# A change to a kernel

A Trainium2 kernel in Tile. Each change is traced through the code before it is run; then its result is given, and at the end why.

## The inputs

From the reference program:

~~~python
D_MODEL = 2048
BATCH = 1
SEQ = 512
DEPTH = 1
N_HEADS_MLA = 8
Q_LORA_RANK = 512
KV_LORA_RANK = 512
QK_NOPE_DIM = 128
QK_ROPE_DIM = 64
QK_HEAD_DIM = QK_NOPE_DIM + QK_ROPE_DIM
V_HEAD_DIM = 128
MLA_WIDTH = N_HEADS_MLA * V_HEAD_DIM
N_HEADS_SB = 8
SB_HEAD_DIM = 128
SB_WIDTH = N_HEADS_SB * SB_HEAD_DIM
D_FF = -(-8 * D_MODEL // (3 * 256)) * 256
D_IN = Q_LORA_RANK + KV_LORA_RANK + QK_ROPE_DIM + 3 * SB_WIDTH + 2 * D_MODEL
Q_BLOCK = 128
ROPE_THETA = 10000.0
EPS = 1e-6
kernel_name = "hybrid_mla_stickbreaking_gated_block"
_drawn_inputs = setup_inputs
def setup_inputs(seed: int = 0) -> dict:
    key = jax.random.key(seed)
    ks = jax.random.split(key, 24)
    f32 = jnp.float32
    def nrm(k, shape, fan_in):
        return jax.random.normal(k, shape, f32) * (fan_in ** -0.5)
    def gain(k, n):
        return 1.0 + 0.02 * jax.random.normal(k, (DEPTH, n), f32)
    x = jax.random.normal(ks[0], (BATCH, SEQ, D_MODEL), f32)
    c = jax.random.normal(ks[1], (BATCH, D_MODEL), f32)
    offset = jax.random.randint(ks[2], (BATCH, 1), 0, 1024, dtype=jnp.int32)
    positions = offset + jnp.arange(SEQ, dtype=jnp.int32)[None, :]
    return {
        "x": x,
        "c": c,
        "positions": positions,
        "w_ada": nrm(ks[3], (DEPTH, D_MODEL, 6 * D_MODEL), D_MODEL),
        "b_ada": 0.02 * jax.random.normal(ks[4], (DEPTH, 6 * D_MODEL), f32),
        "g_norm1": gain(ks[5], D_MODEL),
        "g_norm2": gain(ks[6], D_MODEL),
        "w_in": nrm(ks[7], (DEPTH, D_MODEL, D_IN), D_MODEL),
        "g_q_latent": gain(ks[8], Q_LORA_RANK),
        "g_kv_latent": gain(ks[9], KV_LORA_RANK),
        "w_uq": nrm(ks[10], (DEPTH, Q_LORA_RANK, N_HEADS_MLA * QK_HEAD_DIM), Q_LORA_RANK),
        "w_ukv": nrm(ks[11], (DEPTH, KV_LORA_RANK, N_HEADS_MLA * (QK_NOPE_DIM + V_HEAD_DIM)), KV_LORA_RANK),
        "g_q_head": gain(ks[12], QK_HEAD_DIM),
        "g_k_head": gain(ks[13], QK_HEAD_DIM),
        "w_proj_mla": nrm(ks[14], (DEPTH, MLA_WIDTH, D_MODEL), MLA_WIDTH),
        "w_proj_sb": nrm(ks[15], (DEPTH, SB_WIDTH, D_MODEL), SB_WIDTH),
        "w_out": nrm(ks[16], (DEPTH, D_MODEL, D_MODEL), D_MODEL),
        "w_ffn_in": nrm(ks[17], (DEPTH, D_MODEL, 2 * D_FF), D_MODEL),
        "w_ffn_out": nrm(ks[18], (DEPTH, D_FF, D_MODEL), D_FF),
    }
def setup_inputs(seed=0):
    import zlib
    import numpy as np
    out = dict(_drawn_inputs(seed))
    spreads = {}
    factors = {'g_norm1': 6.739,
     'g_norm2': 4.083,
     'g_q_latent': 8.0,
     'g_kv_latent': 8.0,
     'g_q_head': 8.0,
     'g_k_head': 8.0}
    for name, (base, spread) in spreads.items():
        noise = np.random.default_rng([zlib.crc32(name.encode()), seed]).standard_normal(out[name].shape)
        drawn = base * np.exp(spread * noise) if base else spread * noise
        out[name] = __import__('jax').numpy.asarray(drawn.astype(out[name].dtype))
    for name, factor in factors.items():
        out[name] = (out[name] * factor).astype(out[name].dtype)
    return out
~~~

## The kernel

This version passes the check below. Parts that the changes do not touch are left out, as marked.

~~~python
import math
from contextlib import ExitStack
import numpy as np
import concourse.bass as bass
import concourse.tile as tile
from concourse import mybir
from concourse._compat import with_exitstack
F32 = mybir.dt.float32
F32R = mybir.dt.float32r
BF16 = mybir.dt.bfloat16
I32 = mybir.dt.int32
AF = mybir.ActivationFunctionType
ALU = mybir.AluOpType
P = 128
T = 512
NT = T // P
D = 2048
KD = D // P
LAT = 512
KL = LAT // P
H = 8
DFF = 5632
FT = DFF // P
FG = FT // 4
# ... lines 25 to 61 left out
        self.tc, self.engine, self.on = tc, engine, False
# ... lines 63 to 90 left out
):
    nc = tc.nc
    vec, act, pe = Ordered(tc, nc.vector), Ordered(tc, nc.scalar), Ordered(tc, nc.tensor)
# ... lines 94 to 101 left out
    dp = ctx.enter_context(tc.tile_pool(name="dp", bufs=1, space=bass.MemoryType.DRAM))
    pp = ctx.enter_context(tc.tile_pool(name="pp", bufs=1, space=bass.MemoryType.PSUM))
    uid = [0]
    def nm(s):
        uid[0] += 1
        return f"{s}_{uid[0]}"
    def t2(name, dtype=F32, w=T):
        return tp.tile([P, w], dtype, tag="t2", name=nm(name))
    gpark = [dp.tile([P, T], F32, name=f"gpark_{g}") for g in range(NE + NF)]
    ypark = [dp.tile([P, T], F32, name=f"ypark_{g}") for g in range(H)]
    xpark = [dp.tile([P, T], F32, name=f"xpark_{g}") for g in range(KD)]
    onesw = ep.tile([P, T], F32, name="onesw")
    nc.gpsimd.memset(onesw, 1.0)
    PSB = {"mm": 3, "s": 2, "t": 2, "y": 1}
    def ps(tag, w=T):
# ... lines 117 to 123 left out
    ident = consts[:, 0:P]
# ... lines 125 to 138 left out
    vec.tensor_copy(identb, ident)
# ... lines 140 to 146 left out
    def sync_dma(dst, src):
        tc.keep_in_program_order(nc.sync.dma_start(dst, src))
    def load(src, w=2048):
        raw = rp.tile([P, w], F32, tag="raw", name=nm("raw"))
        sync_dma(raw, src)
        return raw
    def split_w(raw, a, b):
        hi = wp.tile([P, b - a], F32R, tag="whi", name=nm("whi"), bufs=3)
        lo = wp.tile([P, b - a], F32R, tag="wlo", name=nm("wlo"), bufs=3)
        act.copy(hi, raw[:, a:b])
        vec.tensor_tensor(lo, raw[:, a:b], hi.bitcast(F32), ALU.subtract)
        return hi, lo
    def split_t(src, name):
        hi = t2(name + "h", F32R)
        lo = t2(name + "l", F32R)
        act.copy(hi, src)
        vec.tensor_tensor(lo, src, hi.bitcast(F32), ALU.subtract)
# ... lines 164 to 173 left out
    def step(fn, src=None, w=0, a=0, b=0):
        steps.append((fn, src, w, a, b))
    chunk_now = [None, None]
    def fetch(s):
        fn, src, w, a, b = s
        if chunk_now[0] is not src:
            chunk_now[0], chunk_now[1] = src, load(src, w)
# ... lines 181 to 198 left out
    cb = ep.tile([P, D], F32, name="cb")
    cps = []
    ctags = ("mm", "mm", "mm", "s")
    for i in range(D // T):
        cr = t2("crow")[0:1, :]
        nc.scalar.dma_start(cr, c_d[:, i * T:(i + 1) * T])
# ... lines 205 to 210 left out
    def ada_tile(name, j, src):
        ada_part(name, j, src)
# ... lines 213 to 216 left out
    def ada_part(name, j, src):
        raw = load(src)
# ... lines 219 to 227 left out
    for k in range(KD):
        t = t2("xt")
        sync_dma(t, xT[k * P:(k + 1) * P, :])
# ... lines 231 to 241 left out
    def diag_cols(r, c0):
# ... lines 243 to 246 left out
        for part in (rh, rl):
            dg = t2("diag", F32R)
            for t in range(NT):
                vec.tensor_scalar(dg[:, t * P:(t + 1) * P], ident, part[:, t:t + 1], None, ALU.mult)
# ... lines 251 to 255 left out
    def colsum(o, sq, first=True, last=True):
        for t in range(NT):
            pe.matmul(o[:, t:t + 1], sq[:, t * P:(t + 1) * P], ones[:, 0:1],
                             start=first and t == 0, stop=last, skip_group_check=True)
    def rstd_row(o, n, between=None):
# ... lines 261 to 263 left out
        if between:
            between()
# ... lines 266 to 268 left out
        act.copy(r, o)
# ... lines 270 to 285 left out
    def norm_tile(src, rstd, gs, sh, name):
        t = t2("nt")
        vec.scalar_tensor_tensor(t, src, gs, rstd, ALU.mult, ALU.mult)
# ... lines 289 to 322 left out
    vec.on = act.on = True
# ... lines 324 to 333 left out
    for i in range(D // T):
        act.copy(cb[:, i * T:(i + 1) * T], cps[i])
# ... lines 336 to 339 left out
    def between():
        vec.scalar_tensor_tensor(ada["gs1"][:, 0:1], ada["gs1"][:, 0:1], 1.0, col(C_G1), ALU.add, ALU.mult)
        ada_part("sh1", 0, w_ada[0])
    st["rstd1"] = rstd_row(o, D, between)
    vec.tensor_tensor(xt[0], xt[0], st["rstd1"], ALU.mult)
    h = []
    def make_h(k, early=False):
# ... lines 347 to 349 left out
        if not early:
# ... lines 351 to 363 left out
    LTAG = ("t", "t", "s", "s", "mm", "mm", "mm", "y")
# ... lines 365 to 373 left out
    def lat_half():
        st["part"] = []
        for m in range(8):
            t = t2("part")
            (act.copy if m % 2 else vec.tensor_copy)(t, st["lat"][m])
# ... lines 379 to 402 left out
    def gate_mm(g, half, w, start, stop):
        if start:
            gate_part[g] = ps("mm")
        dense(gate_part[g], h, 8, 8 * half, KD, w, start=start, stop=stop)
    def gate_save_half(g):
        t = t2("gpart")
        act.copy(t, gate_part[g])
# ... lines 410 to 441 left out
        vec.on = act.on = False
# ... lines 443 to 459 left out
    def kpe_mm(half, w):
        if half == 0:
            st["kpe"] = ps("mm")
# ... lines 463 to 492 left out
    def kpe_done():
        kr_raw, kpe_sq = rope(st.pop("kpe"), col(C_GKR))
        for j in range(2):
# ... lines 496 to 498 left out
            act.copy(hi[v], kr_raw[v])
            vec.tensor_tensor(x[v], kr_raw[v], hi[v].bitcast(F32), ALU.subtract)
            act.copy(x[z], kr_raw[z])
# ... lines 502 to 507 left out
    def transposes(src, n, pt, i, pr):
        o = ps("t")
        for c in range(n):
            pe.transpose(o[:, c * P:(c + 1) * P], src[:, c * P:(c + 1) * P], ident)
        off = (i - 2 * pr) * P
        ov = o[:, 0:n * P].rearrange("p (c q) -> p c q", q=P)
        for j0 in range(0, n, 2):
# ... lines 515 to 518 left out
            act.copy(hv, ov[:, j0:j1])
# ... lines 520 to 534 left out
    def evac_v(banks):
        out = []
        for b in banks:
            hi, lo = t2("vh", F32R), t2("vl", F32R)
            act.copy(hi, b)
# ... lines 540 to 543 left out
    def gap(n=1):
        for _ in range(n):
# ... lines 546 to 584 left out
    def att_av(hd, pr):
# ... lines 586 to 589 left out
        if pr == 1:
            if hd.key[0] == "a":
                y = t2("y")
                act.copy(y, hd.y)
                nc.scalar.dma_start(ypark[hd.key[1]], y)
            else:
                y_sb[hd.key[1]] = split_t(hd.y, "yb")
            hd.y = None
    def mla_q(hd, w):
        p = ps("mm")
# ... lines 600 to 609 left out
    def mla_k(hd, w):
        p = ps("mm")
# ... lines 612 to 615 left out
    def mla_v(w, b):
        bank = ps("mm")
        for t in (2 * b, 2 * b + 1):
            for kk in range(KL):
                mm3(bank[:, (t % 2) * 256:(t % 2 + 1) * 256], sl(st["ckv"][kk], t * P, (t + 1) * P),
                    sl(w, kk * 256, (kk + 1) * 256), kk == 0, kk == KL - 1)
        return evac_v([bank])[0]
    def mla_rope_q(w):
        p = ps("mm")
        dense(p, st["cq"], KL, 0, KL, w)
        st["rps"] = p
    def mla_rope_fin():
        raw, sq = rope(st.pop("rps"), col(C_GQR))
        qr = []
        for j in range(2):
            q = t2("qr", F32R)
            v, z = halves[j], halves[1 - j]
            act.copy(q[v], raw[v])
# ... lines 634 to 637 left out
    def mla_chunk(w):
        src = w_mla[:, moff[0]:moff[0] + w]
        moff[0] += w
        return src
    src = mla_chunk(512)
    step(mla_rope_q, src, 512, 0, 512)
# ... lines 644 to 646 left out
    def gate_fill(n):
        for _ in range(n):
# ... lines 649 to 651 left out
            if st.get("fhalf", 0) == 0:
# ... lines 653 to 661 left out
    for hh in range(H):
        hd = Head()
        hd.key, hd.j = ("a", hh), hh % 2
# ... lines 665 to 667 left out
        last = hh == H - 1
# ... lines 669 to 671 left out
        else:
            sw = 1024 if last else 1536
        src = mla_chunk(sw)
# ... lines 675 to 679 left out
        step(qk, src, sw, 0, 1024)
# ... lines 681 to 684 left out
        if hd.j == 0:
# ... lines 686 to 688 left out
            step(v_part, src, sw, 1024, 2048)
        elif not last:
            step(mla_rope_q, src, sw, 1024, 1536)
# ... lines 692 to 702 left out
        else:
            gate_fill(1)
            if not last:
# ... lines 706 to 709 left out
    if st.get("fhalf", 0):
# ... lines 711 to 746 left out
    def sb_qk(hd, nme, half, w):
        if half == 0:
            st["sbp"] = ps("mm")
# ... lines 750 to 753 left out
    def sb_v(hd, c, w):
        if c == 0:
            st["vb"] = [ps("mm"), ps("mm")]
        for t in range(NT):
            for kk in range(4):
                k = 4 * c + kk
                mm3(st["vb"][t // 2][:, (t % 2) * 256:(t % 2 + 1) * 256], sl(h[k], t * P, (t + 1) * P),
                    sl(w, kk * 256, (kk + 1) * 256),
# ... lines 762 to 766 left out
    for hp in range(H // 2):
        vt = []
        for j in range(2):
            hd = Head()
            hd.key = ("b", 2 * hp + j)
# ... lines 772 to 791 left out
    def gate_get(g):
        if g in parked and g not in sgt:
            s = t2("sg")
            sync_dma(s, parked[g])
            sgt[g] = s
    y_mla = []
    def y_back(i):
        if i < H:
            y = t2("yl")
            sync_dma(y, ypark[i])
# ... lines 802 to 804 left out
    def merge(b, m, w):
# ... lines 806 to 810 left out
        p = ps("mm")
# ... lines 812 to 834 left out
    def out_half(m, half, w):
        if half == 0:
            st["xr"] = t2("xr")
            sync_dma(st["xr"], xT[m * P:(m + 1) * P, :])
            st["op"] = ps("mm")
# ... lines 840 to 875 left out
    def last_sum(th):
# ... lines 877 to 882 left out
        r = rsqrt_cols(ms, D, 2)
        st["dgh"] = t2("diag")
        for t in range(2):
            vec.tensor_scalar(st["dgh"][:, t * P:(t + 1) * P], ident, r[:, t:t + 1], None, ALU.mult)
    def last_row(th):
        o = ps("y")
        pe.matmul(o[:, 0:256], ones, st.pop("dgh")[:, 0:256], start=True, stop=True)
        act.copy(st["rstd2"][:, half_cols(th)], o[:, 0:256])
# ... lines 891 to 897 left out
        gs, sh = ada["gs2"][:, k:k + 1], ada["sh2"][:, k:k + 1]
        t = x1[k][:, c]
        vec.scalar_tensor_tensor(t, t, gs, st["rstd2"][:, c], ALU.mult, ALU.mult)
        name = ((1, 1), (1, 2), (2, 1), (2, 2))[2 * th + k // 8]
        if name != (2, 1):
            x = t2("x", F32R)
            act.activation(x[:, 0:256], t, AF.Identity, bias=sh)
            vec.scalar_tensor_tensor(x[:, 256:512], t, sh, x[:, 0:256].bitcast(F32), ALU.add, ALU.subtract)
            X[name, k % 8] = x[:, 0:256], x[:, 256:512], x
        act.activation(t, t, AF.Identity, bias=sh)
    def sums(a, b, put):
        lo, hi = slice(0, 256), slice(256, 512)
        s12, s34 = t2("s12"), t2("s34")
        vec.tensor_tensor(s12[:, lo], b[:, hi], a[:, hi], ALU.subtract)
        vec.scalar_tensor_tensor(s12[:, hi], s12[:, lo], -1.0, a[:, lo], ALU.mult, ALU.subtract)
        put(1, split_t(s12, "x12"))
        vec.tensor_tensor(s34[:, lo], a[:, lo], a[:, hi], ALU.subtract)
        vec.scalar_tensor_tensor(s34[:, hi], b[:, lo], -1.0, s12[:, hi], ALU.mult, ALU.subtract)
        put(3, split_t(s34, "x34"))
    def x_sums(j):
        def put(i, pair):
            h_, l_ = pair
            X[i, j] = h_[:, 0:256], l_[:, 0:256]
            X[i + 1, j] = h_[:, 256:512], l_[:, 256:512]
        sums(x1[j], x1[j + 8], put)
        x1[j] = x1[j + 8] = None
    def last_a(w):
        xr = t2("xr")
        sync_dma(xr, xT[LM * P:(LM + 1) * P, :])
        x1.append(xr)
        st["lw"] = [w]
        st["lp"] = [ps("mm"), ps("mm")]
        st["rstd2"] = t2("rstd")
        last_mm(0, range(0, 8))
    def last_b(w):
        st["lw"].append(w)
        ep_cm.__exit__(None, None, None)
        rp_cm.__exit__(None, None, None)
        st["rp2"] = ctx.enter_context(tc.tile_pool(name="rp2", bufs=10, reuse_waits="tile"))
        ffn_begin()
        vec.on = act.on = pe.on = True
        last_mm(0, range(8, 16))
        last_evac(0)
        last_mm(1, range(0, 5))
        last_sum(0)
        last_mm(1, range(5, 10))
        last_row(0)
        last_mm(1, range(10, 16))
        last_evac(1)
        vec.on = act.on = False
        st["lw"] = None
    step(last_a, w_out_f[LM], 2048, 0, 1024)
    step(last_b, w_out_f[LM], 2048, 1024, 2048)
    raws = {}
    BLOCK = {"11": (0, 0), "21": (1, 0), "12": (0, 1), "22": (1, 1),
             "T3": (0, 1)}
    def raw_src(key):
        stage, g, blk, j = key
        kh, col_ = BLOCK[blk]
        if stage == "b":
            q, g = g
            return (w_ff2[g * 4 + 2 * q + col_].rearrange("p (m h x) -> p m h x", m=4, h=2)[:, :, kh], False)
        kp = kh * 4 + j
        if g == 0:
            return w_ff0[kp].rearrange("p (x u c) -> p x u c", u=2, c=P)[:, :, col_], True
        src = w_ff1[(g - 1) * 8 + col_:g * 8:2, :, kp * 256:(kp + 1) * 256]
        return src.rearrange("m p x -> p m x"), False
    def raw_load(key):
        if key in raws:
            return
        r = st["rp2"].tile([P, 1024], F32, tag="raw2", name=nm("raw2"))
        src, km = raw_src(key)
        sync_dma(r.rearrange("p (a b) -> p a b", b=128 if km else 256), src)
        raws[key] = r
    def raw_add(key, onto):
        src, km = raw_src(key)
        nc.gpsimd.dma_start(raws[onto].rearrange("p (a b) -> p a b", b=128 if km else 256), src,
                            accum_op=ALU.add)
    def kmc(key, ap):
        if key[0] == "a" and key[1] == 0:
# ... lines 978 to 1015 stand in the diff
    made = {}
    cur = {"load": 0, "add": 0, "make": 0}
    pieces = []
    def add_piece(args, use):
        pieces.append(args)
        ev.append((len(pieces) - 1, use))
    def add_do(fn):
        ev.append((None, fn))
# ... lines 1024 to 1031 stand in the diff
                    piece_add(*pieces[cur["add"]])
                    cur["add"] += 1
                made[cur["make"]] = piece_make(*pieces[cur["make"]])
                cur["make"] += 1
    def run_ev():
        for i, fn in ev:
            if i is None:
                fn()
            else:
                ahead_to(i, 2, 6)
                fn(made.pop(i))
    def ffn_begin():
        ahead_to(0, 0, 3)
    def prod_mm(bank, hl, w, kk, first, last):
        wh, wl = w
        cs = slice(kk * 512, kk * 512 + 512)
        xh, xl = hl[:2]
        for t in range(2):
            mm3(bank[t], (xh[:, t * P:(t + 1) * P], xl[:, t * P:(t + 1) * P]), (wh[:, cs], wl[:, cs]),
                first, last, skip_group_check=True)
    def tb(*tags):
        return [ps(t) for t in tags]
    def ffn_in_early(g, i):
        G = groups.setdefault(g, {})
        prod = ("E1", "E2")[i]
        for j in range(KD // 4):
            def use(w, j=j):
                if i == j == 0:
                    G["A"] = tb(*(("s", "s"), ("t", "t"))[g % 2])
                for kk in range(2):
                    prod_mm(G["A"], X[PROD[prod][0], 2 * j + kk], w, kk, i == 0 and j == 0 and kk == 0,
                            i == 1 and j == KD // 4 - 1 and kk == 1)
            add_piece(("a", g, prod, j), use)
        def out():
            for t in range(2):
                x = t2(("p1", "s1")[i])
                act.activation(x, G["A"][t], (AF.Copy, AF.Silu)[i])
                if g > 0:
                    nc.gpsimd.dma_start(epark[g, i, t], x)
                else:
                    G[("p1", "s1")[i], t] = x
        add_do(out)
    def ffn_in_group(g, early):
        G = groups.setdefault(g, {})
        n = KD // 4
        def fetch_early(name):
            for t in range(2):
                G[name, t] = t2(name)
                sync_dma(G[name, t], epark[g, ("p1", "s1").index(name), t])
        def product(prod, bank, start, stop):
            def use(w, j):
                if j == 0 and start:
                    G[bank] = tb(*{"A": ("s", "s"), "B": ("t", "t"), "C": ("mm", "mm"), "D": ("mm", "y")}[bank])
                for kk in range(2):
                    prod_mm(G[bank], X[PROD[prod][0], 2 * j + kk], w, kk, start and j == 0 and kk == 0,
                            stop and j == n - 1 and kk == 1)
            for j in range(n):
                add_piece(("a", g, prod, j), lambda w, j=j: use(w, j))
        def both(fn):
            add_do(lambda: [fn(t) for t in range(2)])
        def before_d(t):
            if t == 0:
                G["D"] = tb("mm", "y")
            act.copy(G["D"][t], G["p1", t] if early else G["A"][t])
            if early:
                del G["p1", t]
        def after_p5(t):
            G["z", t] = t2("z")
            act.copy(G["z", t], G["B"][t])
        def after_p6(t):
            if t == 0:
                G["C"] = tb("mm", "mm")
            act.copy(G["C"][t], G["D"][t])
            G["u", t] = t2("u")
            act.copy(G["u", t], G["D"][t])
        def after_p3(t):
            u = G["u", t]
            vec.tensor_tensor(u, u, G["B"][t], ALU.add)
        def after_p7(t):
            z = G["z", t]
            vec.tensor_tensor(z, z, G["C"][t], ALU.add)
        def after_p2(t):
            if early:
                s = G.pop(("s1", t))
            else:
                s = t2("silu")
                act.activation(s, G["A"][t], AF.Silu)
            vec.tensor_tensor(s, s, G.pop(("u", t)), ALU.mult)
            G["a1", t] = s
        def after_p4(t):
            s = t2("silu2")
# ... lines 1123 to 1150 stand in the diff
             for g in range(1, NPRE) for i in range(2) for t in range(2)}
    apark = [dp.tile([P, 7 * T], F32, name=f"apark_{i}") for i in range(2 * FG)]
    yraw = {}
    def pk(i, a, n, part):
        return apark[i].rearrange("p (a h x) -> p a h x", h=2, x=256)[:, a:a + n, part]
    def park(i, a, pair):
        for part, t in enumerate(pair):
            nc.gpsimd.dma_start(pk(i, a, 2, part), t.bitcast(F32).rearrange("p (a x) -> p a x", a=2))
    def back(src, j, o):
        for b in range(2):
            for t in range(2):
                c = j + 2 * b
                pe.matmul(o[:, b * 256 + t * P:b * 256 + (t + 1) * P], src[t][:, c * P:(c + 1) * P], ident,
                          start=b == t == 0, stop=b == t == 1, is_transpose=True, skip_group_check=True)
    def act_back1(g):
        src = [groups[g].pop(("a1", t)) for t in range(2)]
        for j in range(2):
            o = ps(("mm", "y")[j])
            back(src, j, o)
            y = t2("y1")
            act.copy(y, o)
            park(2 * g + j, 0, split_t(y, "y1"))
            yraw[g, j] = y
    def act_back2(g):
        src = [groups[g].pop(("a2", t)) for t in range(2)]
        lo, hi = slice(0, 256), slice(256, 512)
        ss = []
        for j in range(2):
            o = ps(("mm", "y")[j])
            back(src, j, o)
            y2 = t2("y2")
            act.copy(y2, o)
            y1 = yraw.pop((g, j))
            x = t2("x22", F32R)
            act.copy(x[:, 0:256], y2[:, 256:512])
            s12, s34 = t2("s12"), t2("s34")
            vec.tensor_tensor(s12[:, lo], y2[:, hi], y2[:, lo], ALU.subtract)
            vec.scalar_tensor_tensor(s12[:, hi], s12[:, lo], -1.0, y1[:, lo], ALU.mult, ALU.subtract)
            vec.tensor_tensor(s34[:, lo], y1[:, lo], y2[:, lo], ALU.subtract)
            vec.scalar_tensor_tensor(s34[:, hi], y1[:, hi], -1.0, s12[:, hi], ALU.mult, ALU.subtract)
            vec.tensor_tensor(x[:, 256:512], y2[:, 256:512], x[:, 0:256].bitcast(F32), ALU.subtract)
            nc.gpsimd.dma_start(apark[2 * g + j].rearrange("p (a x) -> p a x", x=T)[:, 2], x.bitcast(F32))
            ss.append((s12, s34))
# ... lines 1194 to 1199 stand in the diff
    add_do(first_norms)
    def mark_banks():
        for o in tb("mm", "mm", "mm", "y"):
            pe.matmul(o, onesr, X[(1, 1), 0][2], start=True, stop=True)
    for g in range(0, NPRE, 2):
        for i in range(2):
            ffn_in_early(g, i)
            ffn_in_early(g + 1, i)
    for g in range(FG):
        ffn_in_group(g, g < NPRE)
    def at_product(n, fn):
        i = next(i for i, e in enumerate(ev) if e[0] == n)
        ev.insert(i, (None, fn))
    def second_norms(k):
        norm2(k, 1)
        norm2(k + 8, 1)
        x_sums(k)
    at_product(4, mark_banks)
    at_product(1, lambda: last_sum(1))
    at_product(2, lambda: last_row(1))
# ... lines 1220 to 1286 stand in the diff
                    add_do(lambda i=i: out_tile(q, 0, i, (1,), ("s", "t", "s", "t")[i]))
            if prod == "P1" and ci == q == 0:
# ... lines 1289 to 1311 stand in the diff
            m = 4 * (2 * q + col_) + i
            xres[m] = t2("xo")
            sync_dma(xres[m], xpark[m])
    def out_tile(q, col_, i, rows, tag):
        m = 4 * (2 * q + col_) + i
        o = ps(tag)
# ... lines 1318 to 1324 stand in the diff
        (nc.gpsimd if q == 0 or rows[-1] == 0 else nc.sync).dma_start(outT[m * P:(m + 1) * P, cs], xr[:, cs])
    for ci in range(len(CH)):
        for q in range(2):
            ffn_out_chunk(ci, q)
    run_steps()
    run_ev()
def _km(w):
    k, m = w.shape
    return w.reshape(k // P, P, m // P, P)
def _mmajor(w):
    t = _km(w)
    return np.ascontiguousarray(t.transpose(2, 1, 0, 3)).reshape(w.shape[1] // P, P, -1)
def _pack(inputs):
    a = {k: np.asarray(v) for k, v in inputs.items()}
    f = {}
    f["xT"] = np.ascontiguousarray(a["x"][0].T)
    f["pos"] = np.ascontiguousarray(a["positions"].reshape(1, T))
    colsT = lambda v: v.reshape(-1, P).T
    gq, gk = a["g_q_head"][0], a["g_k_head"][0]
    dup = lambda v: np.concatenate([v, v])[:, None]
    f["cols"] = np.ascontiguousarray(np.concatenate([
        colsT(a["b_ada"][0]), colsT(a["g_norm1"][0]), colsT(a["g_norm2"][0]),
        colsT(a["g_q_latent"][0]), colsT(a["g_kv_latent"][0]),
        gq[:128, None], gk[:128, None], dup(gq[128:]), dup(gk[128:])], axis=1))
    f["consts"] = _consts()
    f["c"] = np.ascontiguousarray(a["c"].reshape(1, D))
    f["w_ada"] = np.ascontiguousarray(a["w_ada"][0].T).reshape(6 * KD, P, D)
    wi = a["w_in"][0]
    lat = _km(wi[:, :8 * P]).reshape(8, 2, P, 8, P)
    f["w_lat"] = np.ascontiguousarray(lat.transpose(0, 2, 1, 3, 4)).reshape(8, P, 2048)
    kpe = wi[:, 1024:1088]
    f["w_kpe"] = _mmajor(np.concatenate([kpe, kpe], axis=1))[0]
    uq = a["w_uq"][0].reshape(LAT, H, 192)
    ukv = a["w_ukv"][0].reshape(LAT, H, 256)
    lin = lambda w: _km(w).transpose(1, 0, 2, 3).reshape(P, -1)
    ropew = [lin(np.concatenate([uq[:, i, 128:], uq[:, i + 1, 128:]], axis=1)) for i in range(0, H, 2)]
    parts = [ropew[0]]
    for hp in range(H // 2):
        h0, h1 = 2 * hp, 2 * hp + 1
        parts += [lin(uq[:, h0, :128]), lin(ukv[:, h0, :128]),
                  lin(np.concatenate([ukv[:, h0, 128:], ukv[:, h1, 128:]], axis=1)),
                  lin(uq[:, h1, :128]), lin(ukv[:, h1, :128])]
        if hp < H // 2 - 1:
            parts.append(ropew[hp + 1])
    f["w_mla"] = np.ascontiguousarray(np.concatenate(parts, axis=1))
    sq, sk, sv = (wi[:, 1088 + i * 1024:1088 + (i + 1) * 1024] for i in range(3))
    sqm, skm = _mmajor(sq), _mmajor(sk)
    parts = []
    for hp in range(H // 2):
        v = lin(sv[:, hp * 256:(hp + 1) * 256])
        parts += [sqm[2 * hp], skm[2 * hp], v[:, :2048], v[:, 2048:], sqm[2 * hp + 1], skm[2 * hp + 1]]
    f["w_sb"] = np.stack(parts)
    f["w_gate"] = _mmajor(wi[:, 4160:])
    pair = lambda w: np.ascontiguousarray(
        _mmajor(w).reshape(8, 2, P, 1024).transpose(0, 2, 1, 3)).reshape(8, P, 2048)
    f["w_pa"] = pair(a["w_proj_mla"][0])
    f["w_pb"] = pair(a["w_proj_sb"][0])
    f["w_out"] = _mmajor(a["w_out"][0])
    fi = _km(a["w_ffn_in"][0])
    idx = np.arange(FT).reshape(FG, 4)
    order = np.stack([idx, idx + FT], axis=2).reshape(FG, 8)
    f0 = fi[:, :, order[0]].reshape(8, 2, P, 8, P)
    f["w_ff0"] = np.ascontiguousarray(f0.transpose(0, 2, 1, 3, 4)).reshape(8, P, 2048)
    f1 = fi[:, :, order[1:].reshape(-1)]
    f["w_ff1"] = np.ascontiguousarray(f1.transpose(2, 1, 0, 3)).reshape(80, P, 2048)
    fo = _km(a["w_ffn_out"][0]).reshape(FG, 4, P, 4, 4, P)
    f["w_ff2"] = np.ascontiguousarray(fo.transpose(0, 3, 2, 4, 1, 5)).reshape(FG * 4, P, 2048)
    return f
_INS = ["xT", "pos", "cols", "consts", "c", "w_ada", "w_lat", "w_kpe", "w_mla", "w_sb",
        "w_gate", "w_pa", "w_pb", "w_out", "w_ff0", "w_ff1", "w_ff2"]
def kernel(**inputs):
    import concourse.bacc as _bacc
    from concourse.bass_utils import run_bass_kernel_spmd as _run
    packed = _pack(inputs)
    nc = _bacc.Bacc("TRN2", target_bir_lowering=False, num_devices=1)
    arrays, args = {}, []
    for name in _INS:
        a = np.ascontiguousarray(packed[name])
        arrays[f"in_{name}_dram"] = a
        args.append(nc.dram_tensor(f"in_{name}_dram", a.shape, mybir.dt.from_np(a.dtype),
                                   kind="ExternalInput").ap())
    args.append(nc.dram_tensor("out_0_dram", (D, T), F32, kind="ExternalOutput").ap())
# ... lines 1407 to 1409 left out
    return np.ascontiguousarray(r.results[0]["out_0_dram"].T)[None]
~~~

## The check

Each version is built for the chip and then run in the instruction-level simulator with its race detector on. The run must end, and the outputs must be finite and agree with the reference within bounds. A version can fail by a data race, a semaphore race, a deadlock, NaN or inf, wrong values, a read of memory that it has not written, or a refusal by the build. The simulator fills memory that was never written with NaN and refuses most reads of bytes that still belong to an earlier tile. Tile gives a tile its slot at its first write; tiles of one tag take their slots in the order in which the code first writes them, while other ready work may be reordered; a deadlock over slots is found when the kernel is built.

## Change 1, to the kernel above

~~~diff
--- before.py
+++ after.py
@@ -978,38 +978,37 @@
             return ap.rearrange("p (k m c) -> p k m c", k=2, m=4)
         return ap.rearrange("p (m k c) -> p k m c", k=2, m=4)
     PROD = {
-        "P1": ((1, 1), "11", None), "P5": (1, "12", "11"), "P7": (3, "T3", None), "P3": (4, "22", None),
-        "P6": (2, "22", "11"), "P2": ((1, 2), "21", None), "P4": ((2, 2), "21", "22"),
-        "E1": ((1, 1), "11", None), "E2": ((1, 2), "21", None),
+        "P1": ((1, 1), (), "11", ("11",), ()),
+        "P5": (1, (("11", "12", "11"),), "11", ("11", "12"), ("12",)),
+        "P6": (2, (("11", "22", "11"),), "11", ("11", "22"), ()),
+        "P3": (4, (), "22", ("22",), ("22",)),
+        "P7": (3, (), "T3", ("T3",), ("T3",)),
+        "P2": ((1, 2), (), "21", ("21",), ()),
+        "P4": ((2, 2), (("21", "21", "11"),), "21", ("21", "11"), ("11", "21")),
+        "E1": ((1, 1), (), "11", ("11",), ("11",)),
+        "E2": ((1, 2), (), "21", ("21",), ("21",)),
+        "E6": (2, (("11", "12", "11"), ("12", "22", "11")), "12", ("11", "12", "22"), ()),
+        "E5": (1, (), "11", ("11",), ("11",)),
+        "E4": ((2, 2), (("21", "21", "12"),), "21", ("21", "12"), ("12", "21")),
+        "K5": (1, (("11", "12", "11"),), "11", ("11", "12"), ()),
+        "K3": (4, (), "22", ("22",), ()),
+        "K7": (3, (("12", "12", "22"),), "12", ("12", "22"), ("12", "22")),
     }
-    INTO = {"a": {"P5": "11", "P6": "11", "P4": "21"}, "b": {"P5": "11", "P6": "22", "P4": "21"}}
-    LAST = {"a": {"P5": ("12",), "P7": ("T3",), "P3": ("22",), "P4": ("11", "21"), "E1": ("11",), "E2": ("21",)},
-            "b": {"P5": ("12",), "P7": ("T3",), "P6": ("11",), "P4": ("21", "22")}}
-    T2_AT = {"a": "11", "b": "22"}
-    def piece_keys(stage, g, prod, j):
-        _, x, y = PROD[prod]
-        if prod == "P4":
-            y = T2_AT[stage]
-        return [(stage, g, b, j) for b in (y, x) if b]
     def piece_add(stage, g, prod, j):
         if prod == "P7":
             raw_add((stage, g, "22", j), (stage, g, "T3", j))
     def piece_make(stage, g, prod, j):
-        _, x, y = PROD[prod]
-        key = (stage, g, x, j)
-        if prod == "P4":
-            y = T2_AT[stage]
-        if y:
-            kd = (stage, g, INTO[stage][prod], j)
-            vec.tensor_tensor(raws[kd], raws[key], raws[stage, g, y, j], ALU.add)
-            key = kd
-        r = raws[key]
+        _, sums_, blk, _, last = PROD[prod]
+        rw = lambda b: raws[stage, g, b, j]
+        for d, x, y in sums_:
+            vec.tensor_tensor(rw(d), rw(x), rw(y), ALU.add)
+        key, r = (stage, g, blk, j), rw(blk)
         hi = wp.tile([P, 1024], F32R, tag="whi", name=nm("whi"), bufs=3)
         lo = wp.tile([P, 1024], F32R, tag="wlo", name=nm("wlo"), bufs=3)
         v4 = lambda t: t.rearrange("p (k m c) -> p k m c", k=2, m=4)
         act.copy(v4(hi), kmc(key, r))
         vec.tensor_tensor(v4(lo), kmc(key, r), v4(hi).bitcast(F32), ALU.subtract)
-        for b in LAST[stage].get(prod, ()):
+        for b in last:
             del raws[stage, g, b, j]
         return hi, lo
     ev = []
@@ -1024,8 +1023,9 @@
     def ahead_to(i, n_make, n_load):
         while cur["load"] < min(i + n_load + 1, len(pieces)) or cur["make"] < min(i + n_make + 1, len(pieces)):
             if cur["load"] <= cur["make"] or cur["load"] < min(i + n_load + 1, len(pieces)):
-                for key in piece_keys(*pieces[cur["load"]]):
-                    raw_load(key)
+                stage, g, prod, j = pieces[cur["load"]]
+                for b in PROD[prod][3]:
+                    raw_load((stage, g, b, j))
                 cur["load"] += 1
             else:
                 while cur["add"] < min(cur["make"] + 4, cur["load"]):
@@ -1123,28 +1123,43 @@
             act.activation(s, G["C"][t], AF.Silu)
             vec.tensor_tensor(s, s, G.pop(("z", t)), ALU.mult)
             G["a2", t] = s
-        if not early:
+        if early:
+            if g > 0:
+                add_do(lambda: fetch_early("p1"))
+            both(before_d)
+            product("E6", "D", False, True)
+            both(after_p6)
+            if g > 0:
+                add_do(lambda: act_back2(g - 1))
+            product("E5", "B", True, False)
+            both(after_p5)
+            product("P7", "C", False, False)
+            both(after_p7)
+            product("P3", "B", False, True)
+            both(after_p3)
+            if g > 0:
+                add_do(lambda: fetch_early("s1"))
+            both(after_p2)
+            product("E4", "C", False, True)
+            both(after_p4)
+        else:
             product("P1", "A", True, False)
-        elif g > 0:
-            add_do(lambda: fetch_early("p1"))
-        if g > 0:
             add_do(lambda: act_back2(g - 1))
-        both(before_d)
-        product("P5", "B", True, False)
-        both(after_p5)
-        product("P6", "D", False, True)
-        both(after_p6)
-        product("P3", "B", False, True)
-        both(after_p3)
-        product("P7", "C", False, False)
-        both(after_p7)
-        if not early:
+            both(before_d)
+            product("P5", "B", True, False)
+            both(after_p5)
+            product("P6", "D", False, True)
+            both(after_p6)
+            product("P3", "B", False, True)
+            both(after_p3)
+            product("P7", "C", False, False)
+            both(after_p7)
+            if g == FG - 1:
+                add_do(lambda: (y_load(0, "P1"), y_load(0, "P5")))
             product("P2", "A", False, True)
-        elif g > 0:
-            add_do(lambda: fetch_early("s1"))
-        both(after_p2)
-        product("P4", "C", False, True)
-        both(after_p4)
+            both(after_p2)
+            product("P4", "C", False, True)
+            both(after_p4)
         add_do(lambda: act_back1(g))
     groups = {}
     epark = {(g, i, t): dp.tile([P, T], F32, name=f"epark_{g}_{i}_{t}")
@@ -1194,6 +1209,21 @@
         for j, (s12, s34) in enumerate(ss):
             park(2 * g + j, 3, split_t(s12, "y12"))
             park(2 * g + j, 5, split_t(s34, "y34"))
+    CH = ((0, 1), (2, 3, 4), (5, 6), (7, 8), (9, 10))
+    NAMES = {"P1": (1, 1), "P5": 1, "P7": 3, "P3": 4, "P6": 2, "P2": (1, 2), "P4": (2, 2)}
+    SLOT = {(1, 1): 0, (1, 2): 1, (2, 2): 2, 1: 3, 2: 4, 3: 5, 4: 6}
+    ORDER = ("P1", "P5", "P6", "P3", "P7", "P2", "P4")
+    BANK = {"P1": "A", "P2": "A", "P5": "B", "P3": "B", "P7": "C", "P4": "C", "P6": "D"}
+    TAGS = {"A": ("s", "s"), "B": ("t", "t"), "C": ("mm", "mm"), "D": ("mm", "y")}
+    Y = {}
+    acc = {}
+    def y_load(ci, prod):
+        c = SLOT[NAMES[prod]]
+        for g in CH[ci]:
+            for j in range(2):
+                t = t2("yb", F32R)
+                sync_dma(t.bitcast(F32), apark[2 * g + j][:, c * T:(c + 1) * T])
+                Y[g, j, prod] = t
     def first_norms():
         for k in range(8):
             norm2(k, 0)
@@ -1220,67 +1250,69 @@
     for k in range(8):
         at_product(3 + k // 2, lambda k=k: norm2(k + 8, 0))
         at_product(7 + 3 * k, lambda k=k: second_norms(k))
-    CH = ((0, 1, 2), (3, 4), (5, 6), (7, 8), (9, 10))
-    NAMES = {"P1": (1, 1), "P5": 1, "P7": 3, "P3": 4, "P6": 2, "P2": (1, 2), "P4": (2, 2)}
-    SLOT = {(1, 1): 0, (1, 2): 1, (2, 2): 2, 1: 3, 2: 4, 3: 5, 4: 6}
-    ORDER = ("P1", "P5", "P7", "P3", "P6", "P2", "P4")
-    BANK = {"P1": "A", "P2": "A", "P5": "B", "P3": "B", "P7": "C", "P4": "C", "P6": "D"}
-    TAGS = {"A": ("s", "s"), "B": ("t", "t"), "C": ("mm", "mm"), "D": ("mm", "y")}
-    Y = {}
-    acc = {}
-    fin = {}
-    def y_load(ci, prod):
-        c = SLOT[NAMES[prod]]
-        for g in CH[ci]:
-            for j in range(2):
-                t = t2("yb", F32R)
-                sync_dma(t.bitcast(F32), apark[2 * g + j][:, c * T:(c + 1) * T])
-                Y[g, j, prod] = t
     def ffn_out_chunk(ci, q):
         B = {}
         gs = CH[ci]
         final = ci == len(CH) - 1
-        def evac(prod):
+        def gather(name, b):
             for t in range(2):
-                bank = B[BANK[prod]][t]
-                if ci == 0:
-                    a = t2("acc")
-                    act.copy(a, bank)
-                    acc[q, prod, t] = a
+                if (q, name, t) in acc:
+                    a = acc[q, name, t]
+                    vec.tensor_tensor(a, a, B[b][t], ALU.add)
                 else:
-                    a = acc[q, prod, t]
-                    vec.tensor_tensor(a, a, bank, ALU.add)
-                if final:
-                    finish(q, prod, t)
+                    a = acc[q, name, t] = t2("acc")
+                    act.copy(a, B[b][t])
+        def seed(b, src):
+            B[b] = tb(*TAGS[b])
+            for t in range(2):
+                act.copy(B[b][t], B[src][t])
+        def after(prod):
+            if prod == "P1":
+                seed("D", "A")
+            if prod == "P5":
+                gather("22", "B")
+            if prod == "P6":
+                seed("C", "D")
+                gather("12", "D")
+            if prod == "P3":
+                gather("12", "B")
+            if prod == "P7":
+                gather("22", "C")
+            if prod == "P2":
+                gather("11", "A")
+            if prod == "P4":
+                gather("21", "C")
+        def between(prod, n):
+            if prod == "P2" and n >= 2:
+                out_tile(q, 1, n - 2, (0, 1), "t")
+            if prod == "P4" and n < 2:
+                out_tile(q, 1, 2 + n, (0, 1), "t")
+            if prod == "P4" and n >= 2:
+                for i in (2 * n - 4, 2 * n - 3):
+                    out_tile(q, 0, i, (0,), "t")
         for prod in ORDER:
-            start = prod in ("P1", "P5", "P7", "P6")
-            if ci == 0 and q == 0:
+            start = prod in ("P1", "P5")
+            if ci == 0 and q == 0 and prod not in ("P1", "P5"):
                 add_do(lambda prod=prod: y_load(0, prod))
+            name = prod if ci else {"P5": "K5", "P3": "K3", "P7": "K7"}.get(prod, prod)
             for gi, g in enumerate(gs):
                 def use(w, prod=prod, gi=gi, g=g, start=start):
                     b = BANK[prod]
                     if gi == 0 and start:
                         B[b] = tb(*TAGS[b])
                     for kk in range(2):
-                        if final and prod == "P2" and gi + kk > 0:
-                            out_tile(q, 1, 2 * gi + kk - 1, (0, 1), ("y", "t", "t")[2 * gi + kk - 1])
-                        if final and prod == "P4":
-                            if gi == kk == 0:
-                                out_tile(q, 1, 3, (0, 1), "y")
-                            else:
-                                out_tile(q, 0, 2 * gi + kk - 1, (0,), ("t", "t", "y")[2 * gi + kk - 1])
-                                if gi == kk == 1:
-                                    out_tile(q, 0, 3, (0,), "t")
+                        if final:
+                            between(prod, 2 * gi + kk)
                         y = Y[g, kk, prod]
                         prod_mm(B[b], (y[:, 0:256], y[:, 256:512]), w, kk, start and gi == 0 and kk == 0,
                                 gi == len(gs) - 1 and kk == 1)
                         if q == 1:
                             del Y[g, kk, prod]
-                add_piece(("b", (q, g), prod, 0), use)
-            add_do(lambda prod=prod: evac(prod))
+                add_piece(("b", (q, g), name, 0), use)
+            add_do(lambda prod=prod: after(prod))
             if final and prod == "P5":
                 add_do(lambda: out_load(q, 1))
-            if final and prod == "P6":
+            if final and prod == "P3":
                 add_do(lambda: out_load(q, 0))
             if final and prod == "P4":
                 for i in range(4):
@@ -1289,23 +1321,6 @@
                 add_do(lambda: act_back2(FG - 1))
             if q == 1 and ci + 1 < len(CH):
                 add_do(lambda prod=prod: y_load(ci + 1, prod))
-    def finish(q, prod, t):
-        get = lambda n: acc[q, n, t]
-        if prod == "P6":
-            u = get("P6")
-            vec.tensor_tensor(u, u, get("P1"), ALU.add)
-            z = get("P5")
-            vec.tensor_tensor(z, z, get("P7"), ALU.add)
-            vec.tensor_tensor(z, z, u, ALU.add)
-            c12 = get("P3")
-            vec.tensor_tensor(c12, c12, u, ALU.add)
-            fin[q, 2, 2, t], fin[q, 1, 2, t] = z, c12
-            c = get("P4")
-            vec.tensor_tensor(c, c, u, ALU.add)
-        if prod == "P2":
-            fin[q, 1, 1, t] = get("P2")
-        if prod == "P4":
-            fin[q, 2, 1, t] = get("P4")
     xres = {}
     def out_load(q, col_):
         for i in range(4):
@@ -1318,7 +1333,7 @@
         for r in rows:
             for t in range(2):
                 pe.transpose(o[:, (2 * r + t) * P:(2 * r + t + 1) * P],
-                             fin[q, r + 1, col_ + 1, t][:, i * P:(i + 1) * P], ident)
+                             acc[q, f"{r + 1}{col_ + 1}", t][:, i * P:(i + 1) * P], ident)
         xr = xres[m]
         cs = slice(256 * rows[0], 256 * rows[-1] + 256)
         vec.scalar_tensor_tensor(xr[:, cs], o[:, cs], (ngt2 if col_ == 0 else ada["gt2"])[:, m:m + 1], xr[:, cs], ALU.mult, ALU.add)
~~~

### Trace

1. Hunks in order.
   - PROD becomes a table of (activation, in-place sums, block, blocks to load, blocks freed). New rows are E6, E5, E4, K5, K3 and K7. `piece_keys`, INTO, LAST and T2_AT go. Tiles touched: `raws` (tag "raw2"), "whi", "wlo".
   - `ahead_to` loads `PROD[prod][3]`.
   - `ffn_in_group` splits. Early groups run E6, E5, P7, P3, E4; the others keep their order, and the last group adds two `y_load` calls.
   - CH, ORDER, BANK, TAGS and `y_load` move up. CH[0] shrinks to two groups, CH[1] grows to three, and ORDER changes.
   - `ffn_out_chunk` replaces `evac` and `finish` with `gather`, `seed` and `after`, so banks C and D are seeded by ScalarE.
   - `out_tile` reads `acc[q, "rc", t]` instead of `fin`.

2. Does the weight algebra of the early groups survive? Old: P5 made 11 := 12+11, P6 made 11 := 22+11, and P4 made 21 := 21+11. New E6 has `(("11", "12", "11"), ("12", "22", "11"))`: 11 becomes 11+12, then 12 becomes 22+11+12, and block "12" is multiplied. E5 multiplies "11", the first sum. E4 adds "12" to "21". The operands equal the old ones.

3. Does E6 find its raw blocks? E1 frees "11" and E2 frees "21", so E6 reloads "11" and loads "12" and "22" through `raw_load`. E5's "11", P3's "22" and E4's "12" are then found in `raws` (`if key in raws: return`). No KeyError.

4. Do those raws fit their pool? The pool is `tile_pool(name="rp2", bufs=10, reuse_waits="tile")`, and each block is a separate tile of tag "raw2". In `ffn_in_group`, n = KD // 4 = 16 // 4 = 4, and `product("E6", "D", False, True)` adds four consecutive pieces.
   - Piece j=0 loads 11_0, 12_0, 22_0: 3 tiles.
   - Piece j=1: 6 live.
   - Piece j=2: 9 live.
   - Piece j=3 loads 11_3 (10 live), then 12_3 (11th) and 22_3 (12th).

   E6's freed list is `()`. So the four pieces need 12 tiles against 10 slots, unless one of the first ten can be finished with earlier.

5. When can one of the first ten be released? 11_j is last read by the make of E5 j (`("11",), ("11",)`). 22_j is last read by the make of P3 j, and 12_j by the make of E4 j. Each of those reads comes after E6 j=3 in the piece list. Tiles of earlier pieces (E1, E2) were released at their own makes, so they only bring the pool down to empty, giving ten slots at most.

6. Could E5 j=0 run ahead of E6 j=3, as its data (11_0, already summed) is ready? Its make writes a "whi" tile, `act.copy(v4(hi), kmc(key, r))`, and a "wlo" tile. Tiles of one tag are first written in code order, and `piece_make` is called in the order of `cur["make"]`. So the whi of E6 j=3 must be written before the whi of E5 j=0. That copy reads `rw("12")` of j=3, after sums that read 12_3 and 22_3. These are the 11th and 12th tiles, whose DMAs have no slot. The circle is: load 12_3 waits for a raw2 slot, the earliest slot to come free is 11_0 at E5 j=0, E5 j=0 waits for its place behind E6 j=3 on whi, and E6 j=3 waits for load 12_3.

7. Could the load order or the lookahead break the circle? `run_ev` calls `ahead_to(i, 2, 6)`, which only moves calls earlier in the code. `sync_dma` keeps loads in program order, and 12_3 precedes everything later. No lookahead value lowers the 12 tiles needed at once. `del raws[...]` does not happen for any of them before E5.

8. Does the old arrangement confirm the reading of the count? Old P5 loaded 11_j and 12_j and freed 12_j at its own make, so 4 of "11" remained. P6 then loaded 22_j, giving 8 live, and P3 freed the "22" tiles. The peak of retained tiles was 8, under 10, with two slots for the next loads. The constant agrees with the old code and not with the new.

9. Does the early branch run at all? It runs for `g < NPRE`. The definition of NPRE is left out, but `for g in range(0, NPRE, 2)` issues the early products, and `epark` uses range(1, NPRE). Group 0 takes `G["p1", t]` directly, a case written for it. With NPRE at least 1, g=0 already reaches step 4.

10. Do the non-early groups fit? P5 frees "12", P6 keeps 11 and 22 (8), P3 frees "22", P7 frees "T3", and P4 frees 11 and 21. That is the old pattern, with no excess.

11. Stage b: chunk 0 has two groups, so K5 and P6 hold 11, 12 and 22 of each, 6 tiles. K7 forms 12+22 and frees both. Three-group chunks free "12" at P5 and peak at 6 plus lookahead. These fit.

12. Stage b sums: bank D is seeded with P1, and P6 accumulates to u. C is seeded with u and gains P7, then P4. B keeps P5+P3. The gathers give 12 = u+P5+P3, 22 = P5+u+P7, 11 = P1+P2 and 21 = u+P7+P4. Old `finish` formed the same sums. The Trainium skill's PSUM page says ScalarE writes leave the written bits alone and a matmul without the first flag adds where the bit is set. `mark_banks` sets them over the mm and y banks with full-width matmuls. B and A are started by their own first matmul.

13. Weighing. Stage b and the algebra hold up on the lines shown. The fault of steps 4 to 6 is certain on every schedule: twelve "raw2" tiles are needed together from ten slots, and the release lies behind the waiting piece in the "whi" order. The scheduler should meet it while the kernel is being built, before any value is computed. The forecast is a deadlock over slots in the first early group.

Verdict before the run: it deadlocks (chance of passing: 4 in 100).

### Result

The version deadlocked.

~~~text
DeadlockException: Deadlock detected!
Tile raw2_2060_11620 (needed by I-11621, InstDMACopy from kernel.py::148) is waiting for a slot of tag 'raw2' of pool 'rp2' (bufs=10); all of that tag's slots are held by raw2_2035_11525, raw2_2036_11527, raw2_2037_11529, raw2_2040_11547, raw2_2041_11549, raw2_2042_11551, raw2_2054_11596, raw2_2055_11598, raw2_2056_11600, raw2_2059_11618.
If the tiles on a line above must be live at the same time, raise bufs= for their tag or give some of them another tag.
  line 1422, in kernel: with tile.TileContext(nc) as tc:
~~~

## Trying a fix

Steps 4 to 6 found it: the ten holders, raw2_2035 to raw2_2059, are three blocks each for E6 j=0 to 2 and 11_3; raw2_2060 is 12_3. Each E5 j must follow its E6 j directly, freeing 11_j early; bufs=12 would need SBUF that no printed line guarantees.

~~~diff
--- before.py
+++ after.py
@@ -1079,5 +1079,5 @@
                 G[name, t] = t2(name)
                 sync_dma(G[name, t], epark[g, ("p1", "s1").index(name), t])
-        def product(prod, bank, start, stop):
+        def product(prod, bank, start, stop, js=range(KD // 4)):
             def use(w, j):
                 if j == 0 and start:
@@ -1086,5 +1086,5 @@
                     prod_mm(G[bank], X[PROD[prod][0], 2 * j + kk], w, kk, start and j == 0 and kk == 0,
                             stop and j == n - 1 and kk == 1)
-            for j in range(n):
+            for j in js:
                 add_piece(("a", g, prod, j), lambda w, j=j: use(w, j))
         def both(fn):
@@ -1128,9 +1128,10 @@
                 add_do(lambda: fetch_early("p1"))
             both(before_d)
-            product("E6", "D", False, True)
+            for j in range(n):
+                product("E6", "D", False, True, (j,))
+                product("E5", "B", True, False, (j,))
             both(after_p6)
             if g > 0:
                 add_do(lambda: act_back2(g - 1))
-            product("E5", "B", True, False)
             both(after_p5)
             product("P7", "C", False, False)
@@ -1310,4 +1311,6 @@
                             del Y[g, kk, prod]
                 add_piece(("b", (q, g), name, 0), use)
+            if prod == "P1" and ci == q == 0:
+                add_do(lambda: act_back2(FG - 1))
             add_do(lambda prod=prod: after(prod))
             if final and prod == "P5":
@@ -1318,6 +1321,4 @@
                 for i in range(4):
                     add_do(lambda i=i: out_tile(q, 0, i, (1,), ("s", "t", "s", "t")[i]))
-            if prod == "P1" and ci == q == 0:
-                add_do(lambda: act_back2(FG - 1))
             if q == 1 and ci + 1 < len(CH):
                 add_do(lambda prod=prod: y_load(ci + 1, prod))
~~~

Interleaved, E6 j=3 needs six kept blocks plus three, nine of ten; P7 then needs eight plus T3. Banks B and D are separate. A hidden cycle is also closed: seed("D", "A") held the only "y" bank while act_back2(FG - 1) wanted it, with the P6 y_load behind its t2 tiles; act_back2 now precedes the seed. The unseen t2 count remains the main risk, so passing is likely, not certain. Chance of passing: 77 in 100.

The patched version passed the check.

The build and run confirm that the patched version passes, though not on a chip. The patch cures the slot fault and keeps the new sums. It gives up the separate runs of E6 and E5, and bank B is taken earlier. "must follow its E6 j directly" is too strong: E6 could free "22" after its sums, as P3 lists it to load. The move of `act_back2(FG - 1)` was not run alone.

## Why change 1 failed

The rule that decides the case is stated with the check: tiles of one tag are first written in code order, so no later make can overtake the starved one to free a slot. The kernel before the change was protected because its P5 loaded two blocks and freed "12" at its own make, which left at most 8 blocks retained after P6.

On a chip. The build stops while the instructions are being ordered, so no program exists and nothing reaches a chip.

The trace in hindsight. Steps 4 to 6 decided it and hold. Step 13's statement that stage b holds up on the lines shown is false. Step 9 rested on NPRE, whose definition is left out; the tile groups in the message (three, three, three and one) fit E6 alone, which stands only in the early branch, and the pass after that branch was changed bears this out. The failing version's build stopped, so its stage b values were never run. The trace named no second fault, but the code has one that this build did not report. After P1 of the first chunk, `seed("D", "A")` takes the one bank that PSB gives "y", and `act_back2(FG - 1)`, queued behind it, wants that bank for j = 1. The bank comes free only after `gather("12", "D")`, whose new "acc" tile has tag t2 and so stands behind the `y2` tile that `act_back2` fills from that bank. The patched version queues `act_back2(FG - 1)` before the seed, which opens this circle.

To carry over. When a change alters when tiles of one tag are loaded or freed, count the tiles that must be live at the fullest piece: those kept from earlier products, those kept by the pieces before it, and all that the piece itself needs. If the count exceeds `bufs`, check whether a release that would make room stands behind the waiting piece, be it by data or by another tag's order.
